# A change to a kernel

A Trainium2 kernel in raw Bass. Each change is traced through the code before it is run; then its result is given, and at the end why.

## The inputs

From the reference program:

~~~python
D_MODEL = 1024
BATCH = 1
SEQ = 256
DEPTH = 2
N_META = 16
LEAD = 128
HG_WIDTH = 512
HG_HEADS = 4
HG_DK = 128
HG_DV = 128
HG_CHUNK = 64
DA_WIDTH = 512
DA_HEADS = 4
DA_DQK = 64
DA_DV = 128
Q_BLOCK = 128
REL_BUCKETS = 32
REL_MAX_DIST = 128
D_FF_DENSE = 2816
N_EXPERTS = 8
TOP_K = 2
D_FF_EXPERT = 3584
MOE_BLOCK = 128
EPS = 1e-6
NEG = -1e30
LB_MAX = 0.999
MIX_WIDTH = HG_WIDTH + DA_WIDTH
W_IN_COLS = 4 * HG_WIDTH + 2 * (DA_HEADS * 2 * DA_DQK) + DA_HEADS * DA_DV
N_DENSE = (DEPTH + 1) // 2
N_MOE = DEPTH // 2
kernel_name = 'hybrid_hgrn2_diffattn_moe'
_drawn_inputs = setup_inputs
def setup_inputs(seed: int = 0) -> dict:
    key = jax.random.key(seed)
    ks = jax.random.split(key, 20)
    f32 = jnp.float32
    nrm = lambda k, shape, scale: jax.random.normal(k, shape, f32) * scale
    gain = lambda k, shape: 1.0 + 0.02 * jax.random.normal(k, shape, f32)
    return {
        'x': nrm(ks[0], (BATCH, SEQ, D_MODEL), 1.0),
        'meta': nrm(ks[1], (N_META, D_MODEL), 1.0),
        'rel_bias': nrm(ks[2], (REL_BUCKETS, DA_HEADS), 0.5),
        'norm_mix': gain(ks[3], (DEPTH, D_MODEL)),
        'w_in': nrm(ks[4], (DEPTH, D_MODEL, W_IN_COLS), D_MODEL ** -0.5),
        'hg_lb_logits': nrm(ks[5], (DEPTH, HG_WIDTH), 0.5),
        'hg_norm_w': gain(ks[6], (DEPTH, HG_DV)),
        'da_lambda': nrm(ks[7], (DEPTH, 4, DA_DQK), 0.1),
        'da_subln_w': gain(ks[8], (DEPTH, DA_DV)),
        'w_out': nrm(ks[9], (DEPTH, MIX_WIDTH, D_MODEL), MIX_WIDTH ** -0.5),
        'norm_ffn': gain(ks[10], (DEPTH, D_MODEL)),
        'dense_w1': nrm(ks[11], (N_DENSE, D_MODEL, D_FF_DENSE), D_MODEL ** -0.5),
        'dense_w3': nrm(ks[12], (N_DENSE, D_MODEL, D_FF_DENSE), D_MODEL ** -0.5),
        'dense_w2': nrm(ks[13], (N_DENSE, D_FF_DENSE, D_MODEL), D_FF_DENSE ** -0.5),
        'moe_router': nrm(ks[14], (N_MOE, D_MODEL, N_EXPERTS), D_MODEL ** -0.5),
        'moe_w1': nrm(ks[15], (N_MOE, N_EXPERTS, D_MODEL, D_FF_EXPERT), D_MODEL ** -0.5),
        'moe_w3': nrm(ks[16], (N_MOE, N_EXPERTS, D_MODEL, D_FF_EXPERT), D_MODEL ** -0.5),
        'moe_w2': nrm(ks[17], (N_MOE, N_EXPERTS, D_FF_EXPERT, D_MODEL), D_FF_EXPERT ** -0.5),
        'final_norm': gain(ks[18], (D_MODEL,)),
    }
def setup_inputs(seed=0):
    import zlib
    import numpy as np
    out = dict(_drawn_inputs(seed))
    spreads = {}
    factors = {'hg_norm_w': 8.956,
     'final_norm': 24.375,
     'da_subln_w': 3.466,
     'hg_lb_logits': 3.027,
     'norm_ffn': 3.079}
    for name, (base, spread) in spreads.items():
        noise = np.random.default_rng([zlib.crc32(name.encode()), seed]).standard_normal(out[name].shape)
        drawn = base * np.exp(spread * noise) if base else spread * noise
        out[name] = jnp.asarray(drawn.astype(out[name].dtype))
    for name, factor in factors.items():
        out[name] = (out[name] * factor).astype(out[name].dtype)
    return out
~~~

## The kernel

This version passes the check below. Parts that the changes do not touch are left out, as marked.

~~~python
from contextlib import ExitStack
import math
import numpy as np
import concourse.bass as bass
from concourse import mybir
P = 128
D = 1024
DC = D // P
META = 16
SEQ = 256
T = META + SEQ
SEG = [(0, META), (META, P), (META + P, P)]
HEADS = 4
# ... lines 14 to 20 stand in the diff
FE = 3584
NE = 8
# ... lines 23 to 28 stand in the diff
HSLOT = SLOT // 2
UNIT = 1024
NW = 4
AHEAD = NW - 1
OVER = 3
NBLK = NE + OVER
BUCKETS = 32
# ... lines 36 to 40 left out
FLOOR = -87.0
LEVELS = [0, 1, 2, 4, 8, 16, 32, 64]
# ... lines 43 to 55 left out
def attention_units(layer):
    return [(q, h) for q in reversed(segs_out(layer)) for h in range(HEADS)]
def level_tasks(layer):
    return [(v, s) for v in range(len(LEVELS)) for s in segs_out(layer)
            if LEVELS[v] * 2 <= SEG[s][1]]
def general_tasks():
    order = [("vec",), ("rel",)] + [("xT", c) for c in range(DC)]
    for l in (0, 1):
# ... lines 64 to 72 stand in the diff
            order += [("hTt", t, g) for t in (0, 1) for g in (0, 1)]
        order += [("o", l, g) for g in segs_out(l)]
        order += [("ms", l, c) for c in MIX_ORDER[4:8]]
        if l == 0:
            order += [("wo", d) for d in range(DC)]
            order.append(("ssq", 1))
            for i in range(0, FC, JC):
                order += [(k, f) for k in ("g", "u") for f in range(i, min(i + JC, FC))]
        else:
            order += [("wo1", half, t) for half in (0, 1) for t in (0, 1)]
# ... lines 83 to 97 left out
def prefix_units():
    units = []
# ... lines 100 to 125 left out
def expert_slots():
    order = [("w1", 0), ("w3", 0)]
# ... lines 128 to 139 left out
def build(nc, A, out):
    with ExitStack() as ctx:
        def sb(name, shape, dt=F32):
            return ctx.enter_context(nc.sbuf_tensor(name, shape, dt))
        def sem(name):
            return ctx.enter_context(nc.semaphore(name))
        ident = sb("ident", [P, P])
        ones = sb("ones", [P, P])
        masks = sb("masks", [P, len(LEVELS), P], U8)
# ... lines 149 to 162 left out
        def at(name, word, shape, dt=F32):
            assert word + int(np.prod(shape[1:])) <= MAP, name
            return nc.alloc_sbuf_tensor_at(name, shape, dt, offset=base + 4 * word)
        W_TILES = HRING // 2 * HSLOT
        W_SPLIT = HRING * HSLOT
        W_HT = W_SPLIT + 2 * NW * UNIT
        W_X = W_HT + DC * T
        W_VTOK = W_X + 2 * DC * T
        W_BIAS = W_VTOK + 6 * HW
        W_END = W_BIAS + HEADS * T
        ring = at("ring", 0, [P, HRING * HSLOT])
        tiles = at("tiles", W_TILES, [P, 13 * HEADS * T])
        level_x = at("level_operands", W_END + 4 * T + 2 * T + 3 * P, [P, 2, HEADS, T])
        WH = at("w_hi", W_SPLIT, [P, NW, UNIT], F32R)
        WL = at("w_lo", W_SPLIT + NW * UNIT, [P, NW, UNIT], F32R)
# ... lines 178 to 184 stand in the diff
        act_hi = at("act_hi", W_TILES, [P, FC, T], F32R)
        act_lo = at("act_lo", W_TILES + FC * T, [P, FC, T], F32R)
        xg_hi = at("xg_hi", W_X + DC * T, [P, DC, P], F32R)
        xg_lo = at("xg_lo", W_X + DC * T + D, [P, DC, P], F32R)
        h_tok = at("h_tok", W_VTOK, [P, 2, D])
        HE = at("expert_h", W_VTOK + 2 * D, [P, 2, SL])
        u_tok = at("u_tok", W_X, [P, 2, D])
        norm_w = at("norm_w", W_BIAS, [P, D])
        u_tokT = at("u_tokT", W_HT, [P, DC, 2 * P])
# ... lines 194 to 197 left out
        het_lo = at("expert_hT_lo", W_END + 4 * SL, [P, 2, SL], F32R)
        tabs = at("expert_tables", W_END + 6 * SL, [P, 8 * P + DC * NE])
        scratch = nc.dram_tensor("bias_rows", [HEADS, P, RELW], F32, kind="Internal")
        def tile(i, n=1):
            return tiles[:, i * HEADS * T:(i + n) * HEADS * T]
        def heads(i):
            return tile(i).rearrange("p (h t) -> p h t", h=HEADS)
        DQ, DK, DV, HV = heads(0), heads(1), heads(2), heads(3)
        EF, SG, Q, G, K, LF, B, ODA = (heads(i) for i in range(4, 12))
# ... lines 207 to 213 stand in the diff
        ONEHOT = tile(5)[0:33, 0:RELW]
        REL = tile(6)[0:33, 0:HEADS]
        RELROW = tile(7)[0:HEADS, 0:RELW]
        LAMIN = tile(8)[:, 0:512]
        LAMP = tile(9)[:, 0:256]
        XTOK = tile(10, 2)[:, 0:2 * D].rearrange("p (t d) -> p t d", t=2)
        MTOK = tile(2)[0:META, 0:D]
        MASKF = tile(3)[:, 0:len(LEVELS) * P].rearrange("p (v t) -> p v t", t=P)
        SQ = tile(0, 2).rearrange("p (c t) -> p c t", c=DC)
        UF = tile(2, 2).rearrange("p (c t) -> p c t", c=DC)
        rstd = SQ[:, 0, :]
        S2 = [small[:, i * 2 * T:(i + 1) * 2 * T].rearrange("p (c t) -> p c t", c=2) for i in (0, 1)]
# ... lines 226 to 236 stand in the diff
        PH, PG, PT = (tabs[:, 2 * i * P:2 * (i + 1) * P].rearrange("p (t s) -> p t s", t=2) for i in range(3))
        IOTA = tabs[:, 6 * P:7 * P]
        UPPER = tabs[:, 7 * P:8 * P]
        ROUT = tabs[:, 8 * P:8 * P + DC * NE].rearrange("p (c e) -> p c e", c=DC)
        def cols(at, n):
            return rt[:, at:at + n]
        LG = cols(0, 16).rearrange("p (t e) -> p t e", t=2)
# ... lines 244 to 263 left out
        banks = [ctx.enter_context(nc.psum_tensor(f"bank{i}", [P, 512], F32)) for i in range(8)]
        g_full = [sem(f"general_full{i}") for i in range(NGB)]
        g_drained = [sem(f"general_drained{i}") for i in range(NGB)]
        def gbank(task):
            return banks[TURN[task] % NGB]
        def full(eng, task):
            i = TURN[task]
            eng.wait_ge(g_full[i % NGB], i // NGB + 1)
        def drained(eng, task):
            i = TURN[task]
            eng.wait_ge(g_drained[i % NGB], i // NGB + 1)
        def drain(ins, task):
            return ins.then_inc(g_drained[TURN[task] % NGB], 1)
# ... lines 277 to 320 left out
        def split_hi(act, n):
            if n >= len(UNITS):
                return
            src, chunks = unit_source(n)
# ... lines 325 to 327 left out
            act.copy(split(WH, n, chunks), src).then_inc(hi_ready, 1)
        def split_lo(dve, n):
            if n >= len(UNITS):
                return
            src, chunks = unit_source(n)
# ... lines 333 to 349 left out
        score_full = sem("attention_scores_full")
        biased = sem("attention_biased")
# ... lines 352 to 356 left out
        av_drained = sem("attention_out_drained")
# ... lines 358 to 362 left out
        k_ready = sem("k_ready")
        b_ready = sem("b_ready")
        t_clamped = sem("silu_clamped")
        t_step = sem("silu_step")
        t_sig = sem("silu_sigmoid_ready")
        qg_ready = sem("silu_ready")
        expb = sem("exp_b_ready")
        qb_ready = sem("qb_ready")
        kdiff = sem("kend_difference_ready")
        kexp = sem("kend_exp_ready")
        kend_ready = sem("kend_ready")
        st_zero = sem("scores_zeroed")
        diff_ready = [sem(f"level_difference_ready{i}") for i in (0, 1)]
        decay_ready = sem("level_decay_ready")
        xq_ready = sem("level_q_ready")
        xk_ready = sem("level_k_ready")
        lv_full = sem("level_scores_full")
        lv_drained = sem("level_scores_drained")
# ... lines 381 to 429 left out
        def difference(eng, v, l):
            m = LEVELS[v]
            if v > 2:
                eng.wait_ge(xq_ready, 7 * l + v - 2)
                eng.wait_ge(xk_ready, 7 * l + v - 2)
            src = level_blocks(B, m)
            ref = src[:, :, m - 1:m] if m <= 8 else src[:, :, :, m - 1:m]
            eng.tensor_tensor(level_blocks(DD[v % 2], m), src, ref.to_broadcast(list(src.shape)),
                              ALU.subtract).then_inc(diff_ready[v % 2], 1)
# ... lines 439 to 450 left out
        def _(sp):
# ... lines 452 to 456 left out
            for n, (kind, i) in enumerate(PREFIX):
                if n >= RING:
                    sp.wait_ge(lo_ready, LAST_UNIT[n - RING] + 1)
                if kind == "w_in":
                    c0 = PROJ[i[1]] * HW
                    src = w_in[i[0]][:, :, c0:c0 + HW]
                elif kind == "w_out":
                    src = w_out[i[0]][:, :, i[1] * HW:(i[1] + 1) * HW]
                elif kind == "w2":
                    src = d2[:, 8 * i[1]:min(8 * i[1] + 8, FC), i[0] * HW:(i[0] + 1) * HW]
                else:
                    src = (d1 if kind == "w1" else d3)[:, :, i * SL:min((i + 1) * SL, FD)]
# ... lines 469 to 514 left out
        def _(pe):
            def bank_free(task):
                i = TURN[task]
                if i >= NGB:
                    pe.wait_ge(g_drained[i % NGB], i // NGB)
            def fin(ins, task):
                ins.then_inc(g_full[TURN[task] % NGB], 1)
            pe.wait_ge(ident_in, 16)
            pe.wait_ge(vec_in, 16 * 7)
            pe.transpose(gbank(("vec",))[:, 0:44], VEC[0:44, :], ident[0:44, 0:44]).then_inc(
# ... lines 525 to 562 left out
            def mean_squares(l, heads):
                o0 = 0 if l == 0 else META
                for c in heads:
                    task = ("ms", l, c)
                    src = MS_DA if c >= 4 else MS_HG
# ... lines 568 to 570 left out
            def to_tokens(l, name, src, k):
                for g, (t0, tn) in enumerate(SEG):
                    task = ("vt", l, name, g)
                    bank_free(task)
                    for h in range(HEADS):
                        i = pe.transpose(gbank(task)[0:tn, h * P:(h + 1) * P], src[:, h, t0:t0 + tn], ident[:, :])
                    fin(i, task)
            units0 = 0
            lv0 = 0
            av0 = 0
            for l in (0, 1):
# ... lines 582 to 585 left out
                drained(pe, ("proj", l, "dv", JC - 1))
                to_tokens(l, "dv", DV, 0)
                units = attention_units(l)
                def score(i):
# ... lines 590 to 592 left out
                    if units0 + i > 0:
                        pe.wait_ge(biased, units0 + i)
# ... lines 595 to 598 left out
                    ins.then_inc(score_full, 1)
                def weights_t(i):
                    q, h = units[i]
                    qn = SEG[q][1]
                    pe.wait_ge(a_ready, units0 + i + 1)
                    if units0 + i > 0:
                        pe.wait_ge(aT_drained, units0 + i)
# ... lines 606 to 610 left out
                def weigh_v(i):
                    q, h = units[i]
                    qn = SEG[q][1]
                    n = av0 + i // HEADS
                    pe.wait_ge(aT_drained, units0 + i + 1)
                    if h == 0 and n >= 2:
                        pe.wait_ge(av_drained, n - 1)
                    for g in range(q + 1):
                        kn = SEG[g][1]
# ... lines 620 to 625 stand in the diff
                for i in range(16):
                    project(l, ORDER2[i // 4], i % 4)
                    if i < len(units):
                        score(i)
                    if 0 <= i - 2 < len(units):
# ... lines 631 to 646 stand in the diff
                    drained(pe, ("kt", l, g))
                    drained(pe, ("vt", l, "hv", g))
                    bank_free(task)
                    for h in range(HEADS):
                        i = pe.matmul(gbank(task)[:, h * P:(h + 1) * P], KTOK[0:tn, g, h * P:(h + 1) * P],
                                      vtok[0:tn, 1, g, h * P:(h + 1) * P], start=True, stop=True)
                    fin(i, task)
                mean_squares(l, MIX_ORDER[0:4])
                if l == 1:
                    for t in (0, 1):
                        for g in (0, 1):
                            task = ("hTt", t, g)
                            bank_free(task)
                            for c in range(4):
# ... lines 661 to 685 stand in the diff
                    t0, tn = SEG[g]
                    task = ("o", l, g)
                    drained(pe, ("vt", l, "hv", g))
                    if g > 0:
                        drained(pe, ("state", l, g - 1))
                    bank_free(task)
                    for h in range(HEADS):
                        o = gbank(task)[:, h * P:h * P + tn]
                        i = pe.matmul(o, vtok[0:tn, 1, g, h * P:(h + 1) * P], ST[g][0:tn, h, :], start=True,
# ... lines 695 to 702 left out
                if l == 0:
# ... lines 704 to 710 left out
                    drained(pe, ("u", FC - 1))
# ... lines 712 to 761 left out
            for t in (0, 1):
                drained(pe, ("rT", t, 0))
                drained(pe, ("rT", t, 1))
# ... lines 765 to 777 left out
            drained(pe, task)
# ... lines 779 to 867 left out
        def _(act):
# ... lines 869 to 901 left out
            def inverse_roots(l, heads):
# ... lines 903 to 908 left out
                for c in heads:
                    drained(act, ("ms", l, c))
                    dst = (MS_DA if c >= 4 else MS_HG)[:, c % 4, o0:T]
                    act.activation(dst, dst, ACT.Exp, scale=-0.5).then_inc(mix_rstd, 1)
            def mix_halves(l, heads):
                o0 = 0 if l == 0 else META
                for h in heads:
                    act.wait_ge(mix_float, 8 * l + (h + 4) % 8 + 1)
                    act.copy(XH[:, h, o0:T], (ODA if h >= 4 else OHG)[:, h % 4, o0:T]).then_inc(mh_ready, 1)
            def copy_proj(l, s, dst):
                for j in range(JC):
# ... lines 920 to 922 left out
                    drain(act.copy(dst[:, j, :], gbank(task)[:, 0:T]), task)
            def copy_vt(l, name, k):
                for g, (t0, tn) in enumerate(SEG):
                    task = ("vt", l, name, g)
                    full(act, task)
                    drain(act.copy(vtok[0:tn, k, g, :], gbank(task)[0:tn, :]), task)
            units0 = 0
            av0 = 0
            for l in (0, 1):
# ... lines 932 to 942 left out
                units = attention_units(l)
                def exps(i):
# ... lines 945 to 948 left out
                    act.wait_ge(biased, units0 + i + 1)
# ... lines 950 to 954 left out
                def copy_at(i):
                    q, h = units[i]
                    qn = SEG[q][1]
                    act.wait_ge(aT_full, units0 + i + 1)
                    if i > 0:
                        act.wait_ge(av_full, units0 + i)
# ... lines 961 to 964 left out
                def copy_av(i):
                    q = units[i][0]
                    t0, tn = SEG[q]
                    n = av0 + i // HEADS
                    act.wait_ge(av_full, units0 + i + 1)
                    act.copy(ODA[:, :, t0:t0 + tn],
                             banks[6 + n % 2][:, :].rearrange("p (h t) -> p h t", h=HEADS)[:, :, 0:tn]
                             ).then_inc(av_drained, 1)
                def decays(v):
                    m = LEVELS[v]
                    act.wait_ge(diff_ready[v % 2], differences(l, v))
                    for half in (0, 1):
                        part = level_part(DD[v % 2], m, half)
                        ins = act.activation(part, part, ACT.Exp, scale=1.0 if half else -1.0)
                    ins.then_inc(decay_ready, 1)
                def sigmoid_of_tmp(i, step):
                    if step == 0:
                        act.wait_ge(t_clamped, 2 * l + i + 1)
                        act.activation(TMP, TMP, ACT.Exp, scale=-1.0).then_inc(t_step, 1)
                    elif step == 1:
                        act.wait_ge(t_step, 4 * l + 2 * i + 1)
                        act.activation(TMP, TMP, ACT.Ln, bias=1.0).then_inc(t_step, 1)
                    else:
                        act.wait_ge(t_step, 4 * l + 2 * i + 2)
                        act.activation(TMP, TMP, ACT.Exp, scale=-1.0).then_inc(t_sig, 1)
                dsts = {"hq": Q, "hg": G, "hv": HV}
                for i in range(16):
# ... lines 992 to 995 left out
                    if s != "hf":
                        task = ("proj", l, s, j)
                        full(act, task)
                        drain(act.copy(dsts[s][:, j, :], gbank(task)[:, 0:T]), task)
# ... lines 1000 to 1003 left out
                    if i == 4:
                        drained(act, ("proj", l, "hf", JC - 1))
                        act.activation(EF, EF, ACT.Exp, scale=-1.0).then_inc(f_exp, 1)
                    if i == 5:
                        act.wait_ge(f_exp, l + 1)
                        act.activation(SG, EF, ACT.Ln, bias=1.0).then_inc(f_ln, 1)
                    if i == 6:
                        act.wait_ge(f_ln, l + 1)
                        act.activation(SG, SG, ACT.Exp, scale=-1.0).then_inc(f_sig, 1)
# ... lines 1013 to 1015 left out
                    if i in (9, 10, 11):
                        sigmoid_of_tmp(0, i - 9)
                    if i == 12:
                        act.wait_ge(kdiff, l + 1)
                        act.activation(KEND[:, :, 0:SEG[2][0]], KEND[:, :, 0:SEG[2][0]], ACT.Exp).then_inc(kexp, 1)
                    if i in (12, 13):
                        decays(i - 11)
                    if i == 14:
                        act.wait_ge(b_ready, l + 1)
# ... lines 1025 to 1042 stand in the diff
                        for g in (0, 1):
                            task = ("hTt", t, g)
# ... lines 1045 to 1052 stand in the diff
                    full(act, task)
                    drain(act.copy(OHG[:, :, t0:t0 + tn],
                                   gbank(task)[:, :].rearrange("p (h t) -> p h t", h=HEADS)[:, :, 0:tn]), task)
                drained(act, ("o", l, 2))
                act.activation(MS_HG[:, :, o0:T], OHG[:, :, o0:T], ACT.Square).then_inc(mix_sq, 1)
                mix_halves(l, MIX_ORDER[0:4])
                inverse_roots(l, MIX_ORDER[4:8])
                mix_halves(l, MIX_ORDER[4:8])
                units0 += len(units)
                av0 += len(units) // HEADS
                if l == 0:
                    for c in range(DC):
                        split_hi(act, UNIT_OF[("wo", c)] + AHEAD)
                        drained(act, ("wo", c))
# ... lines 1067 to 1069 left out
                    def act_high(f):
                        drained(act, ("u", f))
                        act.copy(act_hi[:, f, :], ACTF[:, f % 2, :]).then_inc(ah_ready, 1)
                    for i in range(0, FC, JC):
                        n = min(JC, FC - i)
                        for f in range(i, i + n):
# ... lines 1076 to 1078 left out
                            drain(act.activation(SGF[:, f % JC, :], gbank(task)[:, 0:T], ACT.Silu), task)
# ... lines 1080 to 1090 left out
            for t in (0, 1):
                drained(act, ("wo1", 0, t))
                drained(act, ("wo1", 1, t))
# ... lines 1094 to 1097 left out
            def high_unit(n, m):
# ... lines 1099 to 1108 left out
                src = half_slot(half)[:, (m % 2) * UNIT:(m % 2 + 1) * UNIT]
                act.copy(WH[:, (len(UNITS) + m) % NW, :], src).then_inc(hi_ready, 1)
            for m in range(AHEAD):
                high_unit(0, m)
            for t in (0, 1):
                for g in (0, 1):
                    task = ("rT", t, g)
                    full(act, task)
                    drain(act.copy(UTR[:, 4 * g:4 * g + 4, t * P:(t + 1) * P],
# ... lines 1118 to 1126 left out
            def expert_block(n):
# ... lines 1128 to 1132 left out
                def turn(s):
# ... lines 1134 to 1136 left out
                    act.copy(het_hi[:, s % 2, :], banks[4][:, :]).then_inc(het_hi_ready, 1)
                m = 0
                for kind, s in EXPERT:
                    for u in range(4):
# ... lines 1141 to 1144 left out
                        if (kind, s) == ("w2", NS - 1) and u == 0:
                            act.wait_ge(y_half_full, n + 1)
                            act.copy(YS[:, 0:512], banks[5][:, :]).then_inc(y_ready[0], 1)
                        m += 1
                    if kind == "w1":
# ... lines 1150 to 1153 left out
                        act.activation(SGE[:, b, :], banks[b][:, :], ACT.Silu).then_inc(G_free[b], 1)
                        if s == 0:
                            act.wait_ge(pT_full, n + 1)
                            act.copy(PT, banks[7][:, 0:2 * P].rearrange("p (t s) -> p t s", t=2)).then_inc(pT_ready, 1)
# ... lines 1158 to 1177 left out
        def _(dve):
# ... lines 1179 to 1186 left out
            drain(dve.tensor_copy(vecT[:, 0:44], gbank(("vec",))[:, 0:44]), ("vec",))
            drained(dve, ("vec",))
            for c in range(DC):
                task = ("xT", c)
                full(dve, task)
                drain(dve.tensor_copy(hT[:, c, :], gbank(task)[:, 0:T]), task)
            def normed(k, col):
                dve.wait_ge(rstd_ready, k + 1)
                for c in range(DC + 2):
                    if c < DC:
                        dve.scalar_tensor_tensor(UF[:, c, :], hT[:, c, :], vecT[:, col + c:col + c + 1], rstd,
                                                 ALU.mult, ALU.mult).then_inc(uf_ready, 1)
# ... lines 1199 to 1202 left out
            def softmax_in(l, i):
# ... lines 1204 to 1208 left out
                dve.wait_ge(score_full, n + 1)
# ... lines 1210 to 1214 left out
                for c in (0, 1):
                    ins = dve.scalar_tensor_tensor(S2[b][0:qn, c, 0:kn], banks[3 + c][0:qn, 0:kn], 0.125,
# ... lines 1217 to 1219 left out
                dve.tensor_scalar(stat[0:qn, 4 * b:4 * b + 2], stat[0:qn, 4 * b:4 * b + 2], -1.0, None,
                                  ALU.mult).then_inc(biased, 1)
            def softmax_out(l, i):
# ... lines 1223 to 1234 left out
                dve.scalar_tensor_tensor(AA[b][0:qn, 0:kn], S2[b][0:qn, 0, 0:kn], r[:, 0:1], AA[b][0:qn, 0:kn],
                                         ALU.mult, ALU.add).then_inc(a_ready, 1)
            units0 = 0
            lv0 = 0
            for l in (0, 1):
# ... lines 1240 to 1245 left out
                if l == 0:
# ... lines 1247 to 1250 left out
                    dve.tensor_reduce(lamt[:, 0:4], LAMP.rearrange("p (k d) -> p k d", d=64), AX.X, ALU.add).then_inc(lam_ready, 1)
                    dve.wait_ge(lam_ready, 2)
                    link(dve.tensor_tensor(lbt[:, 1, :], vecT[:, 32:36], vecT[:, 36:40], ALU.subtract))
                    dve.tensor_scalar(lbt[:, 1, :], lbt[:, 1, :], -FLOOR, None, ALU.min).then_inc(lam_ready, 1)
# ... lines 1255 to 1263 left out
                    dve.tensor_scalar(omlb[:, 1, :], lbt[:, 1, :], -1.0, 1.0, ALU.mult, ALU.add).then_inc(init_done, 1)
                units = attention_units(l)
                levels = level_tasks(l)
                def decayed_q(v):
                    m = LEVELS[v]
                    dve.wait_ge(decay_ready, 7 * l + v)
                    if v > 2:
# ... lines 1271 to 1276 stand in the diff
                for i in range(16):
                    split_lo(dve, UNIT_OF[("proj", l, ORDER2[i // 4], i % 4)] + AHEAD)
                    if i < 4:
                        task = ("proj", l, "hf", i)
                        full(dve, task)
                        drain(dve.tensor_scalar(EF[:, i, :], gbank(task)[:, 0:T], FLOOR, None, ALU.max), task)
                    if i < len(units):
                        softmax_in(l, i)
                    if 0 <= i - 1 < len(units):
                        softmax_out(l, i - 1)
                    if i == 7:
                        dve.wait_ge(f_sig, l + 1)
                        for h in range(HEADS):
                            ins = dve.scalar_tensor_tensor(K[:, h, :], EF[:, h, :], omlb[:, l, h:h + 1], SG[:, h, :],
                                                           ALU.mult, ALU.mult)
                        ins.then_inc(k_ready, 1)
                    if i == 9:
                        dve.wait_ge(f_log, l + 1)
                        for h in range(HEADS):
                            for t0, tn in SEG:
# ... lines 1297 to 1317 stand in the diff
                    if g == 0:
                        drain(dve.tensor_copy(STATE[0].rearrange("p h v -> p (h v)"), gbank(task)[:, :]), task)
                        drained(dve, task)
                        dve.wait_ge(expb, 2 * l + 2)
                    else:
                        for h in range(HEADS):
# ... lines 1324 to 1346 stand in the diff
                    if v == 3:
                        for h in range(HEADS):
                            dve.wait_ge(mix_rstd, 8 * l + h + 1)
                            dve.scalar_tensor_tensor(ODA[:, h, o0:T], ODA[:, h, o0:T], subw[:, l:l + 1],
                                                     MS_DA[:, h, o0:T], ALU.mult, ALU.mult).then_inc(mix_float, 1)
                def mix_low(h):
# ... lines 1353 to 1356 left out
                dve.wait_ge(qg_ready, 2 * l + 2)
                dve.tensor_tensor(OHG[:, :, o0:T], OHG[:, :, o0:T], G[:, :, o0:T], ALU.mult).then_inc(gated, 1)
# ... lines 1359 to 1361 left out
                for h in range(HEADS):
                    dve.wait_ge(mix_rstd, 8 * l + 4 + h + 1)
                    dve.scalar_tensor_tensor(OHG[:, h, o0:T], OHG[:, h, o0:T], vecT[:, 40 + l:41 + l],
                                             MS_HG[:, h, o0:T], ALU.mult, ALU.mult).then_inc(mix_float, 1)
# ... lines 1366 to 1370 left out
                if l == 0:
                    for d in range(DC):
# ... lines 1373 to 1375 left out
                        drain(dve.tensor_tensor(hT[:, d, :], hT[:, d, :], gbank(task)[:, 0:T], ALU.add), task)
                    drained(dve, ("wo", DC - 1))
# ... lines 1378 to 1382 left out
                    for i in range(0, FC, JC):
# ... lines 1384 to 1386 left out
                        for f in range(i, i + n):
# ... lines 1388 to 1390 left out
                            drained(dve, ("g", f))
                            if f >= 2:
                                dve.wait_ge(al_ready, f - 1)
                            drain(dve.tensor_tensor(ACTF[:, f % 2, :], SGF[:, f % JC, :], gbank(task)[:, 0:T],
# ... lines 1395 to 1405 left out
            for half in (0, 1):
                for u in range(DC // 2):
                    split_lo(dve, UNIT_OF[("wo1", 1, 1)] - (2 - half) * (DC // 2) + 1 + u + AHEAD)
                for t in (0, 1):
                    task = ("wo1", half, t)
                    full(dve, task)
                    drained(dve, ("hTt", t, half))
                    h = HTOK[:, t, half * 512:(half + 1) * 512]
                    drain(dve.tensor_tensor(h, h, gbank(task)[:, :], ALU.add), task)
            drained(dve, ("wo1", 1, 1))
            dve.wait_ge(tables_in, 16 * 4)
            for t in (0, 1):
                dve.wait_ge(tok_rstd, t + 1)
                dve.scalar_tensor_tensor(UTOK[:, t, :], HTOK[:, t, :], RSUM[:, t:t + 1], NFW[:, :], ALU.mult,
                                         ALU.mult).then_inc(utok_ready, 1)
            def low_unit(n, m):
                dve.wait_ge(hi_ready, len(UNITS) + n * BLOCK_UNITS + m + 1)
                i = (len(UNITS) + m) % NW
                src = half_slot(m // 2)[:, (m % 2) * UNIT:(m % 2 + 1) * UNIT]
                dve.tensor_tensor(WL[:, i, :], src, WH[:, i, :].bitcast(F32), ALU.subtract).then_inc(lo_ready, 1)
# ... lines 1426 to 1430 left out
            drain(dve.tensor_copy(LG, gbank(task)[:, 0:2 * NE].rearrange("p (t e) -> p t e", t=2)), task)
            drained(dve, task)
# ... lines 1433 to 1449 left out
            drain(dve.tensor_scalar(OV, gbank(task)[:, 2 * NE:3 * NE], float(P), None, ALU.is_gt), task)
            drained(dve, task)
# ... lines 1452 to 1480 left out
            for t in (0, 1):
                dve.tensor_tensor(SELR[:, t], SEL, TMP8[:, t, :].unsqueeze(1).to_broadcast([P, OVER, NE]), ALU.mult)
                ins = dve.tensor_tensor(SELG[:, t], SEL, GX[:, t, 0:NE].unsqueeze(1).to_broadcast([P, OVER, NE]),
# ... lines 1484 to 1494 left out
            def expert_block(n):
# ... lines 1496 to 1510 left out
                def product(s):
# ... lines 1512 to 1516 left out
                    dve.tensor_tensor(HE[:, b, :], SGE[:, b, :], banks[2 + b][:, :], ALU.mult).then_inc(he_ready, 1)
# ... lines 1518 to 1534 left out
                dve.tensor_copy(YS[:, 512:1024], banks[6][:, :]).then_inc(y_ready[1], 1)
# ... lines 1536 to 1551 left out
            for t in (0, 1):
                ins = dve.scalar_tensor_tensor(OUTT[:, t, :], HTOK[:, t, :], RSUM[:, 2 + t:3 + t], FNW[:, :], ALU.mult, ALU.mult)
            ins.then_inc(out_ready, 1)
        @block.gpsimd
        def _(pool):
            link = chain(pool, pool_step)
            drained(pool, ("rel",))
            pool.dma_start(scratch.ap(), RELROW.unsqueeze(1).to_broadcast([HEADS, P, RELW])).then_inc(rows_out, 16)
# ... lines 1560 to 1564 left out
            for l in (0, 1):
                pool.wait_ge(f_sig, l + 1)
                for h in range(HEADS):
                    ins = pool.tensor_scalar(LF[:, h, :], SG[:, h, :], omlb[:, l, h:h + 1], lbt[:, l, h:h + 1],
                                             ALU.mult, ALU.add)
                ins.then_inc(f_gate, 1)
                pool.wait_ge(b_ready, l + 1)
                pool.wait_ge(k_ready, l + 1)
                for t0, tn in SEG[0:2]:
                    end = B[:, :, t0 + tn - 1:t0 + tn].to_broadcast([P, HEADS, tn])
                    ins = pool.tensor_tensor(KEND[:, :, t0:t0 + tn], end, B[:, :, t0:t0 + tn], ALU.subtract)
# ... lines 1576 to 1581 stand in the diff
                    if v > 2:
                        levels = level_tasks(l)
                        pool.wait_ge(lv_full, (0 if l == 0 else len(level_tasks(0)))
                                     + sum(1 for a, _ in levels if a <= v - 2))
                    pool.tensor_tensor(level_part(X[v % 2], m, 0), level_part(K, m, 0), level_part(DD[v % 2], m, 0),
                                       ALU.mult).then_inc(xk_ready, 1)
                pool.wait_ge(kexp, l + 1)
                pool.tensor_tensor(KEND[:, :, 0:SEG[2][0]], K[:, :, 0:SEG[2][0]], KEND[:, :, 0:SEG[2][0]],
# ... lines 1590 to 1608 stand in the diff
            pool.dma_start(UPPER, A["upper"]).then_inc(tables_in, 16)
            pool.dma_start(ROUT, A["moe_router"][0].rearrange("(c p) e -> p c e", p=P)).then_inc(tables_in, 16)
            pool.wait_ge(tables_in, 16 * 4)
            pool.wait_ge(utok_ready, 2)
            pool.dma_start(FNW[:, :], A["final_norm"].partition_broadcast(P)).then_inc(fnw_in, 16)
            pool.wait_ge(fnw_in, 16)
_INS = ['x', 'meta', 'rel_bias', 'norm_mix', 'w_in', 'hg_lb_logits', 'hg_norm_w', 'da_lambda', 'da_subln_w',
        'w_out', 'norm_ffn', 'dense_w1', 'dense_w3', 'dense_w2', 'moe_router', 'moe_w1', 'moe_w3', 'moe_w2',
        'final_norm']
def constants():
# ... lines 1619 to 1630 left out
    masks = np.zeros((P, len(LEVELS), P), np.float32)
# ... lines 1632 to 1659 left out
~~~

## The check

Each version is built for the chip and then run in the instruction-level simulator with its race detector on. The run must end, and the outputs must be finite and agree with the reference within bounds. A version can fail by a data race, a semaphore race, a deadlock, NaN or inf, wrong values, a read of memory that it has not written, or a refusal by the build. The simulator fills memory that was never written with NaN and refuses most reads of bytes that still belong to an earlier tile.

## Change 1, to the kernel above

~~~diff
--- before.py
+++ after.py
@@ -14,7 +14,7 @@
 HW = 512
 PROJ = {"hq": 0, "hf": 1, "hv": 2, "hg": 3, "dq": 4, "dk": 5, "dv": 6}
 ORDER1 = ["dq", "dk", "dv"]
-ORDER2 = ["hf", "hq", "hg", "hv"]
+ORDER2 = ["hf", "hq", "hv", "hg"]
 MIX_ORDER = (4, 5, 6, 7, 0, 1, 2, 3)
 FD = 2816
 FC = FD // P
@@ -23,6 +23,9 @@
 SL = 512
 NS = FE // SL
 JC = SL // P
+AT_VT = 12
+AT_KT = 13
+AT_LEVEL = 13
 RING = 3
 SLOT = 4096
 HRING = 14
@@ -64,9 +67,12 @@
         order.append(("ssq", 2 * l))
         order += [("proj", l, s, j) for s in ORDER1 for j in range(JC)]
         order += [("vt", l, "dv", g) for g in range(3)]
-        order += [("proj", l, s, j) for s in ORDER2 for j in range(JC)]
-        order += [("vt", l, "hv", g) for g in range(3)]
-        order += [("kt", l, g) for g in (0, 1)]
+        for i in range(16):
+            order.append(("proj", l, ORDER2[i // 4], i % 4))
+            if i == AT_VT:
+                order += [("vt", l, "hv", g) for g in range(3)]
+            if i == AT_KT:
+                order += [("kt", l, g) for g in (0, 1)]
         order += [("state", l, g) for g in (0, 1)]
         order += [("ms", l, c) for c in MIX_ORDER[0:4]]
         if l == 1:
@@ -178,7 +184,7 @@
         hT = at("hT", W_HT, [P, DC, T])
         XH = at("x_hi", W_X, [P, DC, T], F32R)
         XL = at("x_lo", W_X + DC * T, [P, DC, T], F32R)
-        scores = at("hgrn_scores", W_X, [P, DC * T])
+        states = at("hgrn_states", W_X, [P, 2 * HW])
         vtok = at("vtok", W_VTOK, [P, 2, 3, HW])
         bias = at("bias", W_BIAS, [P, HEADS, T])
         small = at("small", W_END, [P, 2 * 2 * T + 2 * T + 3 * P])
@@ -207,7 +213,7 @@
         TMP = heads(12)
         X = [level_x[:, i] for i in (0, 1)]
         DD = [DV, LF]
-        MS_DA, MS_HG = DQ, DK
+        MS_DA, MS_HG = DQ, EF
         OHG = K
         KEND, QB = EF, SG
         VEC = tile(4)[0:48, 0:P]
@@ -226,11 +232,10 @@
         AA = [small[:, 4 * T + i * T:4 * T + (i + 1) * T] for i in (0, 1)]
         AT = small[:, 6 * T:6 * T + 3 * P].rearrange("p (g q) -> p g q", g=3)
         KTOK = small[:, 0:2 * HW].rearrange("p (g n) -> p g n", g=2)
-        ST = [scores[:, 2 * HW:2 * HW + 64].rearrange("p (h t) -> p h t", h=HEADS),
-              scores[:, 0:HW].rearrange("p (h t) -> p h t", h=HEADS),
-              scores[:, HW:2 * HW].rearrange("p (h t) -> p h t", h=HEADS)]
-        STATE = [scores[:, 2 * HW + 64 + i * HW:2 * HW + 64 + (i + 1) * HW].rearrange("p (h v) -> p h v", h=HEADS)
-                 for i in (0, 1)]
+        ST = [tile(1)[:, 2 * HW:2 * HW + 64].rearrange("p (h t) -> p h t", h=HEADS),
+              tile(1)[:, 0:HW].rearrange("p (h t) -> p h t", h=HEADS),
+              tile(1)[:, HW:2 * HW].rearrange("p (h t) -> p h t", h=HEADS)]
+        STATE = [states[:, i * HW:(i + 1) * HW].rearrange("p (h v) -> p h v", h=HEADS) for i in (0, 1)]
         SGF = tile(11).rearrange("p (b t) -> p b t", b=JC)
         ACTF = small[:, 0:2 * T].rearrange("p (b t) -> p b t", b=2)
         HTOK, UTOK, UTR, NFW, FNW, YS, JUNK, OUTT = h_tok, u_tok, u_tokT, norm_w, norm_w, y_sb, junk, u_tok
@@ -620,6 +625,28 @@
                         ins = pe.matmul(banks[6 + n % 2][:, h * P:h * P + qn], vtok[0:kn, 0, g, h * P:(h + 1) * P],
                                         AT[0:kn, g, 0:qn], start=g == 0, stop=g == q)
                     ins.then_inc(av_full, 1)
+                levels = level_tasks(l)
+                def level_scores(v):
+                    if v == 0:
+                        pe.wait_ge(k_ready, l + 1)
+                        pe.wait_ge(qg_ready, 2 * l + 1)
+                        pe.wait_ge(biased, units0 + len(units))
+                    else:
+                        pe.wait_ge(xq_ready, 7 * l + v)
+                        pe.wait_ge(xk_ready, 7 * l + v)
+                    for i, (a, g) in enumerate(levels):
+                        if a != v:
+                            continue
+                        t0, tn = SEG[g]
+                        n = lv0 + i
+                        if n >= 2:
+                            pe.wait_ge(lv_drained, n - 1)
+                        for h in range(HEADS):
+                            lo = K if v == 0 else X[v % 2]
+                            hi = Q if v == 0 else X[v % 2]
+                            ins = pe.matmul(banks[3 + n % 2][0:tn, h * P:h * P + tn], lo[:, h, t0:t0 + tn],
+                                            hi[:, h, t0:t0 + tn], start=True, stop=True)
+                        ins.then_inc(lv_full, 1)
                 if l == 0:
                     pe.wait_ge(bias_in, 16)
                 drained(pe, ("vt", l, "dv", 2))
@@ -631,16 +658,21 @@
                         weights_t(i - 2)
                     if 0 <= i - 3 < len(units):
                         weigh_v(i - 3)
-                drained(pe, ("proj", l, "hv", JC - 1))
-                to_tokens(l, "hv", HV, 1)
-                pe.wait_ge(kend_ready, l + 1)
-                for g in (0, 1):
-                    t0, tn = SEG[g]
-                    task = ("kt", l, g)
-                    bank_free(task)
-                    for h in range(HEADS):
-                        i = pe.transpose(gbank(task)[0:tn, h * P:(h + 1) * P], KEND[:, h, t0:t0 + tn], ident[:, :])
-                    fin(i, task)
+                    if i == AT_VT:
+                        drained(pe, ("proj", l, "hv", JC - 1))
+                        to_tokens(l, "hv", HV, 1)
+                    if i == AT_KT:
+                        pe.wait_ge(kend_ready, l + 1)
+                        for g in (0, 1):
+                            t0, tn = SEG[g]
+                            task = ("kt", l, g)
+                            bank_free(task)
+                            for h in range(HEADS):
+                                ins = pe.transpose(gbank(task)[0:tn, h * P:(h + 1) * P], KEND[:, h, t0:t0 + tn],
+                                                   ident[:, :])
+                            fin(ins, task)
+                    if i >= AT_LEVEL:
+                        level_scores(i - AT_LEVEL)
                 for g in (0, 1):
                     tn = SEG[g][1]
                     task = ("state", l, g)
@@ -661,25 +693,8 @@
                                 i = pe.transpose(gbank(task)[:, c * P:(c + 1) * P],
                                                  hT[:, 4 * g + c, META + t * P:META + (t + 1) * P], ident[:, :])
                             fin(i, task)
-                levels = level_tasks(l)
-                pe.wait_ge(k_ready, l + 1)
-                pe.wait_ge(qg_ready, 2 * l + 1)
-                for i, (v, g) in enumerate(levels):
-                    t0, tn = SEG[g]
-                    n = lv0 + i
-                    if i < 2:
-                        pe.wait_ge(av_drained, av0 + len(units) // HEADS)
-                    if n >= 2:
-                        pe.wait_ge(lv_drained, n - 1)
-                    if v > 0:
-                        pe.wait_ge(xq_ready, 7 * l + v)
-                        pe.wait_ge(xk_ready, 7 * l + v)
-                    for h in range(HEADS):
-                        lo = K if v == 0 else X[v % 2]
-                        hi = Q if v == 0 else X[v % 2]
-                        ins = pe.matmul(banks[6 + n % 2][0:tn, h * P:h * P + tn], lo[:, h, t0:t0 + tn],
-                                        hi[:, h, t0:t0 + tn], start=True, stop=True)
-                    ins.then_inc(lv_full, 1)
+                for v in range(16 - AT_LEVEL, len(LEVELS)):
+                    level_scores(v)
                 pe.wait_ge(lv_drained, lv0 + len(levels))
                 pe.wait_ge(qb_ready, l + 1)
                 for g in segs_out(l):
@@ -1025,18 +1040,20 @@
                         act.wait_ge(k_ready, l + 1)
                         act.activation(SG, B, ACT.Exp).then_inc(expb, 1)
                         act.activation(bend[:, :], B[:, :, SEG[1][0] + P - 1], ACT.Exp).then_inc(expb, 1)
-                    if i in (14, 15):
-                        sigmoid_of_tmp(1, i - 14)
-                sigmoid_of_tmp(1, 2)
+                    if i == AT_VT:
+                        copy_vt(l, "hv", 1)
+                    if i == AT_KT:
+                        for g in (0, 1):
+                            tn = SEG[g][1]
+                            task = ("kt", l, g)
+                            full(act, task)
+                            drain(act.copy(KTOK[0:tn, g, :], gbank(task)[0:tn, :]), task)
+                decays(3)
                 o0 = 0 if l == 0 else META
                 act.wait_ge(av_drained, av0 + len(units) // HEADS)
                 act.activation(MS_DA[:, :, o0:T], ODA[:, :, o0:T], ACT.Square).then_inc(mix_sq, 1)
-                copy_vt(l, "hv", 1)
-                for g in (0, 1):
-                    tn = SEG[g][1]
-                    task = ("kt", l, g)
-                    full(act, task)
-                    drain(act.copy(KTOK[0:tn, g, :], gbank(task)[0:tn, :]), task)
+                decays(4)
+                sigmoid_of_tmp(1, 0)
                 inverse_roots(l, MIX_ORDER[0:4])
                 if l == 1:
                     for t in (0, 1):
@@ -1045,8 +1062,10 @@
                             full(act, task)
                             full(act, ("state", l, 0))
                             drain(act.copy(HTOK[:, t, g * 512:(g + 1) * 512], gbank(task)[:, :]), task)
-                for v in range(3, len(LEVELS)):
+                for v in range(5, len(LEVELS)):
                     decays(v)
+                    if v < 7:
+                        sigmoid_of_tmp(1, v - 4)
                 for g in segs_out(l):
                     t0, tn = SEG[g]
                     task = ("o", l, g)
@@ -1271,6 +1290,19 @@
                         dve.wait_ge(lv_full, lv0 + sum(1 for a, _ in levels if a <= v - 2))
                     dve.tensor_tensor(level_part(X[v % 2], m, 1), level_part(Q, m, 1), level_part(DD[v % 2], m, 1),
                                       ALU.mult).then_inc(xq_ready, 1)
+                def level_drain(v):
+                    for i, (a, g) in enumerate(levels):
+                        if a != v:
+                            continue
+                        tn = SEG[g][1]
+                        n = lv0 + i
+                        dve.wait_ge(lv_full, n + 1)
+                        if n > 0:
+                            dve.wait_ge(lv_drained, n)
+                        m = masks[0:tn, v, 0:tn].unsqueeze(1).to_broadcast([tn, HEADS, tn])
+                        dve.copy_predicated(ST[g][0:tn, :, :], m,
+                                            banks[3 + n % 2][0:tn, :].rearrange("p (h t) -> p h t", h=HEADS)[:, :, 0:tn]
+                                            ).then_inc(lv_drained, 1)
                 for s in ORDER1:
                     for j in range(JC):
                         split_lo(dve, UNIT_OF[("proj", l, s, j)] + AHEAD)
@@ -1297,21 +1329,26 @@
                                 ins = dve.tensor_tensor_scan(B[:, h, t0:t0 + tn], ones[:, 0:tn], LF[:, h, t0:t0 + tn],
                                                              0.0, ALU.mult, ALU.add)
                         ins.then_inc(b_ready, 1)
-                    if i in (8, 13):
-                        src, k = ((Q, 0), (G, 1))[i // 13]
-                        drained(dve, ("proj", l, "hq" if k == 0 else "hg", JC - 1))
-                        if k == 1:
-                            dve.wait_ge(qg_ready, 2 * l + 1)
-                        dve.tensor_scalar(TMP, src, FLOOR, None, ALU.max).then_inc(t_clamped, 1)
+                    if i == 8:
+                        drained(dve, ("proj", l, "hq", JC - 1))
+                        dve.tensor_scalar(TMP, Q, FLOOR, None, ALU.max).then_inc(t_clamped, 1)
                     if i in (10, 11):
                         if i == 10:
                             dve.wait_ge(b_ready, l + 1)
                             full(dve, ("vt", l, "dv", 2))
                         difference(dve, i - 9, l)
-                    if i in (14, 15):
-                        if i == 14:
-                            dve.wait_ge(qg_ready, 2 * l + 1)
-                        decayed_q(i - 13)
+                    if i == 13:
+                        dve.wait_ge(qg_ready, 2 * l + 1)
+                        decayed_q(1)
+                    if i == 14:
+                        decayed_q(2)
+                        dve.wait_ge(st_zero, l + 1)
+                    if i > AT_LEVEL:
+                        level_drain(i - AT_LEVEL - 1)
+                    if i == 14:
+                        difference(dve, 3, l)
+                    if i == 15:
+                        decayed_q(3)
                 for g in (0, 1):
                     task = ("state", l, g)
                     full(dve, task)
@@ -1324,23 +1361,12 @@
                             ins = dve.scalar_tensor_tensor(STATE[1][:, h, :], STATE[0][:, h, :], bend[:, h:h + 1],
                                                            gbank(task)[:, h * P:(h + 1) * P], ALU.mult, ALU.add)
                         drain(ins, task)
-                difference(dve, 3, l)
-                dve.wait_ge(st_zero, l + 1)
+                drained(dve, ("proj", l, "hg", JC - 1))
+                dve.tensor_scalar(TMP, G, FLOOR, None, ALU.max).then_inc(t_clamped, 1)
                 o0 = 0 if l == 0 else META
-                for v in range(len(LEVELS)):
-                    for i, (a, g) in enumerate(levels):
-                        if a != v:
-                            continue
-                        tn = SEG[g][1]
-                        n = lv0 + i
-                        dve.wait_ge(lv_full, n + 1)
-                        if n > 0:
-                            dve.wait_ge(lv_drained, n)
-                        m = masks[0:tn, v, 0:tn].unsqueeze(1).to_broadcast([tn, HEADS, tn])
-                        dve.copy_predicated(ST[g][0:tn, :, :], m,
-                                            banks[6 + n % 2][0:tn, :].rearrange("p (h t) -> p h t", h=HEADS)[:, :, 0:tn]
-                                            ).then_inc(lv_drained, 1)
-                    if v > 0 and v + 2 < len(LEVELS):
+                for v in range(15 - AT_LEVEL, len(LEVELS)):
+                    level_drain(v)
+                    if v + 2 < len(LEVELS):
                         decayed_q(v + 2)
                     if v in (2, 4):
                         difference(dve, v + 3, l)
@@ -1576,6 +1602,9 @@
                 ins.then_inc(kdiff, 1)
                 pool.wait_ge(t_sig, 2 * l + 1)
                 pool.tensor_tensor(Q, Q, TMP, ALU.mult).then_inc(qg_ready, 1)
+                pool.wait_ge(qg_ready, 2 * l + 1)
+                pool.wait_ge(score_full, sum(len(attention_units(k)) for k in range(l + 1)))
+                pool.memset(tile(1)[:, 0:2 * HW + 64], 0.0).then_inc(st_zero, 1)
                 def decayed_k(v):
                     m = LEVELS[v]
                     pool.wait_ge(decay_ready, 7 * l + v)
@@ -1590,19 +1619,17 @@
                                    ALU.mult).then_inc(kend_ready, 1)
                 decayed_k(1)
                 decayed_k(2)
-                full(pool, ("proj", l, "hv", JC - 1))
-                pool.memset(scores[:, 0:2 * HW + 64], 0.0).then_inc(st_zero, 1)
                 difference(pool, 4, l)
+                pool.wait_ge(expb, 2 * l + 1)
+                pool.tensor_tensor(QB[:, :, META:T], Q[:, :, META:T], SG[:, :, META:T], ALU.mult).then_inc(qb_ready, 1)
                 decayed_k(3)
                 decayed_k(4)
                 difference(pool, 6, l)
-                pool.wait_ge(expb, 2 * l + 1)
-                pool.wait_ge(qg_ready, 2 * l + 1)
-                pool.tensor_tensor(QB[:, :, META:T], Q[:, :, META:T], SG[:, :, META:T], ALU.mult).then_inc(qb_ready, 1)
-                for v in (5, 6, 7):
-                    decayed_k(v)
+                decayed_k(5)
                 pool.wait_ge(t_sig, 2 * l + 2)
                 pool.tensor_tensor(G, G, TMP, ALU.mult).then_inc(qg_ready, 1)
+                decayed_k(6)
+                decayed_k(7)
             pool.wait_ge(mix_ready, 16)
             pool.dma_start(NFW[:, :], A["norm_ffn"][1].partition_broadcast(P)).then_inc(tables_in, 16)
             pool.dma_start(IOTA, A["iota"]).then_inc(tables_in, 16)
~~~

### Trace

1. Hunks in order.
 - Constants: ORDER2 becomes hf, hq, hv, hg. AT_VT = 12, AT_KT = 13 and AT_LEVEL = 13 are added.
 - Task order: vt "hv" goes after projection 12, and kt after projection 13.
 - Buffers: `scores` becomes `states` (W_X, 1024 words); MS_HG moves from DK to EF; ST moves to `tile(1)` (DK).
 - PE: `level_scores(v)` is added, on banks `3 + n % 2` instead of `6 + n % 2`. vt, kt and the first levels move into the 16-trip loop.
 - ACT: copy_vt, the KTOK copies, decays and sigmoid steps are moved.
 - DVE: `level_drain(v)` is added, partly inside the loop; the clamp of G moves after the states.
 - Pool: the memset of ST is earlier, with a score_full wait; QB and the G multiply are moved.

2. Task order. PE on trip 12 issues project(12) and then `to_tokens(l, "hv", HV, 1)`; on trip 13 it issues project(13) and then kt. The list appends in that same order, and ACT drains in it. hv is now trips 8 to 11, so `drained(pe, ("proj", l, "hv", JC - 1))` on trip 12 needs ACT's trip 11 only. The turns agree.

3. Does ST fit in tile(1)? 2*512 + 64 = 1088 words, and HEADS*T = 4*272 = 1088. It fits exactly. DK is still the attention key operand, so the memset must follow the last score. Pool waits `score_full` for the sum of units through layer l, and PE increments that semaphore on the score matmul itself. DVE waits `st_zero` before its first copy_predicated, so those bytes are written before use.

4. MS_HG on EF, which is also KEND. PE reads KEND in the kt transposes; ACT waits `full(act, task)` for kt before it later squares OHG into MS_HG. The last reader has finished by then.

5. STATE on words 0 to 1023 of W_X, which XH also holds. The DVE writes follow `full(dve, ("state", l, 0))`. The Trainium skill's TensorE page says matmuls start and complete in program order, so all 16 projections have finished reading XH. `mix_halves` for heads 4 to 7 starts at word 4*272 = 1088, beyond STATE; heads 0 to 3 come after the o tasks. No overlap in time.

6. KTOK covers small words 0 to 1023, shared with S2. In layer 0 the last softmax_out (unit 11) is DVE trip 12. PE's weights_t(11) on trip 13 waits `a_ready` of 12 and precedes kt, so a full kt implies S2 has been read. That reuse is ordered.

7. Banks 3 and 4. The softmax reads them, and level 0 waits `biased` at units0 + len(units). That closes the reuse inside a layer. Across layers, PE waits `lv_drained` at lv0 + len(levels) before o, so layer 1's scores cannot overtake the level reads.

8. Can the levels inside the loop always get free banks? First the task count. `o0 = 0 if l == 0 else META` and the META-sized ST[0] show that layer 0 produces all three segments. segs_out itself is not printed. For v = 0, 1, 2 the test `LEVELS[v] * 2 <= SEG[s][1]` gives 0, 2 and 4 against 16, so each level has three tasks in layer 0: v=0 is n = 0, 1, 2; v=1 is n = 3, 4, 5; v=2 is n = 6, 7, 8.

9. PE trip 13, `level_scores(0)`: n = 0 and 1 need no drain, and n = 2 needs `lv_drained` >= 1. DVE runs `level_drain(i - AT_LEVEL - 1)` when `i > AT_LEVEL`, so level_drain(0) is on DVE trip 14. Before it stand split_lo, decayed_q(2) and st_zero. The decays of v = 1 and 2 are ACT trips 12 and 13, printed ahead of ACT's kt copies; st_zero precedes Pool's `kexp` wait and its multiply into KEND. All are reachable, so lv_drained reaches 3.

10. PE trip 14, `level_scores(1)`: n = 3, 4, 5 need lv_drained 2, 3, 4. The value 4 comes from the first task of level_drain(1), on DVE trip 15. The split_lo there runs AHEAD = 3 units on; its waits are left out, though a ring of NW = 4 would tie it to project(14), which PE has already issued. After level_drain(1), lv_drained is 6.

11. PE trip 15: project(15), then `level_scores(2)`, because `i >= AT_LEVEL` gives argument 2. n = 6 needs 5 and n = 7 needs 6; both are met. n = 8 needs `pe.wait_ge(lv_drained, n - 1)`, that is 7. The seventh increment is the drain of n = 6, inside level_drain(2).

12. Where is level_drain(2) issued? The DVE loop stops at i = 15 with level_drain(1). Next, DVE does difference and decayed_q work up to decayed_q(3), whose decay ACT supplies after project(15). Then it enters `for g in (0, 1): task = ("state", l, g); full(dve, task)`. Only after both states and the TMP clamp does `for v in range(15 - AT_LEVEL, len(LEVELS))` begin, at v = 2.

13. Who fills state 0? PE does, in its own `for g in (0, 1)` block after the 16-trip loop, and hence after the blocked `level_scores(2)`. PE waits for lv_drained 7; DVE waits for g_full of state 0 and cannot reach the drain; both queues are followed in program order. No other printed line increments lv_drained. The cycle has two members and does not depend on timing.

14. Would layer 1 do the same? It has two segments, so with lv0 = 21 the v = 2 tasks need lv_drained 24 and 25, and two level drains supply 21 + 4 = 25. The loop counts suit two tasks a level; layer 0's third task breaks them.

15. Remaining places, briefly. G's clamp after the states waits for `drained` of hg. t_sig 2l+2 and the G multiply follow decayed_k(5) on Pool, and ACT's steps between decays 5 and 6 supply it. Nothing there is met earlier than trip 15 of layer 0.

16. Weighing: the address moves and bank moves close on printed waits. The certain fault is in layer 0: PE stops at n = 8 on lv_drained >= 7 while DVE stops at state 0. The only support not printed is the body of segs_out, and o0 = 0 with ST[0] fixes its count at three. The forecast is a deadlock in the first layer.

Verdict before the run: it deadlocks (chance of passing: 4 in 100).

### Result

The version deadlocked.

~~~text
DeadlockException: Deadlock detected!
simulate(): machine quiescent with 35 timeline(s) still parked — deadlock:
  core 0 I-103: parked on SemWait { wait: SyncWait { sync_type: semaphore, id: 124, ant_name: Some("weights_lo_ready"), wait_mode: sem_ge_imm, wait_value: Some(32), wait_reg: None }, receive_overhead_ns: 0 }
  core 0 I-11500: parked on SemWait { wait: SyncWait { sync_type: semaphore, id: 102, ant_name: Some("general_full2"), wait_mode: sem_ge_imm, wait_value: Some(16), wait_reg: None }, receive_overhead_ns: 7 }
  core 0 I-13675: parked on SemWait { wait: SyncWait { sync_type: semaphore, id: 177, ant_name: Some("level_scores_full"), wait_mode: sem_ge_imm, wait_value: Some(9), wait_reg: None }, receive_overhead_ns: 35 }
  core 0 I-2246: parked on SemWait { wait: SyncWait { sync_type: semaphore, id: 178, ant_name: Some("level_scores_drained"), wait_mode: sem_ge_imm, wait_value: Some(7), wait_reg: None }, receive_overhead_ns: 29 }
  core 0 I-9001: parked on SemWait { wait: SyncWait { sync_type: semaphore, id: 162, ant_name: Some("silu_clamped"), wait_mode: sem_ge_imm, wait_value: Some(2), wait_reg: None }, receive_overhead_ns: 8 }
[cut]
~~~

## Trying a fix

Steps 11 to 13 found it. `level_scores_drained` 7 is PE at n = 8; `general_full2` 16 is turn 47, `("state", 0, 0)`, where DVE stops; `level_scores_full` 9 is likely Pool in decayed_k(4). Level 2's drain must precede the states; PE's early levels stay.

~~~diff
--- before.py
+++ after.py
@@ -1350,4 +1350,5 @@
                     if i == 15:
                         decayed_q(3)
+                level_drain(15 - AT_LEVEL)
                 for g in (0, 1):
                     task = ("state", l, g)
@@ -1366,5 +1367,6 @@
                 o0 = 0 if l == 0 else META
                 for v in range(15 - AT_LEVEL, len(LEVELS)):
-                    level_drain(v)
+                    if v > 15 - AT_LEVEL:
+                        level_drain(v)
                     if v + 2 < len(LEVELS):
                         decayed_q(v + 2)
~~~

DVE drains n = 6 before it waits for state 0, so lv_drained reaches 7 and PE issues n = 8 and then the states. Each level is still drained once, for 21 and 14 tasks. Layer 1 also drains level 2 before its states, and PE issues those scores earlier still. The remaining risk is a race over the moved EF, DK or small regions in left-out lines, which the deadlock would have hidden. Chance of passing: 82 in 100.

The patched version passed the check.

The run confirms the order on both layers; the patched version was not run on a chip. The patch cures the fault and leaves `level_scores` in the loop. DVE now waits for all of level 2 before the states. "must precede the states" holds for n = 6 alone; the drains of n = 7 and 8 need not. The forecast's "21 and 14 tasks" is false: layer 1 has 16. To name turn 47 the try took NGB as three, and the line that sets NGB is left out; the printed task list puts state 0 of layer 0 at turn 47, which agrees with the stop at `general_full2` 16.

## Why change 1 failed

The rule is the code's: each queue runs its printed waits in order, so a drain that one engine needs before it fills a task cannot stand behind the other engine's wait for that task. Before the change, the level matmuls and their drains both followed the states. A chip would hang too; the Trainium skill's page on debugging hangs names unsatisfiable semaphore waits as a cause.

The trace in hindsight. The forecast was right. Steps 11 to 13 decided it, and the patched version bears them out.

Step 12, "Next, DVE does difference and decayed_q work", is false: `difference(dve, 3, l)` is on trip 14, and only `decayed_q(3)` follows `level_drain(1)`.

Step 15, "ACT's steps between decays 5 and 6 supply it", is false: only step 1 falls there; step 2, which increments `t_sig`, follows `decays(6)`. No cycle results.

Step 10 leaned on left-out `split_lo` waits, and step 8 inferred segs_out; the count at the stop bears out three tasks a level. So step 16's "The only support not printed is the body of segs_out" is false: the `split_lo` waits of step 10 are left out too.

To carry over. When matmuls that share two banks move ahead of another task on one engine, count for the layer with the most tasks per level how many drains the last matmul needs, and check that the draining engine issues them before it waits for anything the matmul engine issues later.
